# A change to a kernel

A Trainium2 kernel in raw Bass. Each change is traced through the code before it is run; then its result is given, and at the end why.

## The inputs

From the reference program:

~~~python
D_MODEL = 1024
BATCH = 1
SEQ = 256
DEPTH = 2
CONV_CH = D_MODEL // 2
CONV_WIDTH = 31
NSA_HEADS = 8
NSA_KV_HEADS = 2
HEAD_DIM = (D_MODEL // 2) // NSA_HEADS
CMP_BLOCK = 32
CMP_STRIDE = 16
CMP_HIDDEN = 256
SEL_BLOCK = 64
SEL_TOP_N = 16
WINDOW = 512
Q_BLOCK = 128
FORCE_SCORE = 1e4
SHORT_CONV_WIDTH = 3
MEM_LEN = 256
XA_HEADS = 4
XA_HEAD_DIM = D_MODEL // XA_HEADS
N_GROUPS = 4
EXPERTS_PER_GROUP = 8
N_EXPERTS = N_GROUPS * EXPERTS_PER_GROUP
EXPERT_HIDDEN = D_MODEL // 2
EXPERT_TOP_K = 2
DISPATCH_ROWS = 256
DN_ALPHA = (2 * DEPTH) ** 0.25
DN_BETA = (8 * DEPTH) ** -0.25
LN_EPS = 1e-5
NEG_INF = -1e30
KV_COLS = NSA_KV_HEADS * HEAD_DIM
EVEN_SPLIT_SIZES = (CONV_CH, CONV_CH, NSA_HEADS * HEAD_DIM, KV_COLS, KV_COLS, KV_COLS, KV_COLS, KV_COLS, KV_COLS, 3 * NSA_HEADS)
EVEN_IN_COLS = sum(EVEN_SPLIT_SIZES)
kernel_name = 'hybrid_conformer_nsa_shortconv_hmoe'
~~~

The reference program's inputs, by name, type and shape:

~~~text
x: float32 [1, 256, 1024]
mem: float32 [1, 256, 1024]
mem_wk: float32 [1024, 1024]
mem_wv: float32 [1024, 1024]
ev_w_in: float32 [1, 1024, 2328]
ev_conv_w: float32 [1, 31, 512]
ev_conv_b: float32 [1, 512]
ev_cnorm_g: float32 [1, 512]
ev_cnorm_b: float32 [1, 512]
ev_cmp_pe_k: float32 [1, 32, 64]
ev_cmp_w1_k: float32 [1, 2048, 256]
ev_cmp_w2_k: float32 [1, 256, 64]
ev_cmp_pe_v: float32 [1, 32, 64]
ev_cmp_w1_v: float32 [1, 2048, 256]
ev_cmp_w2_v: float32 [1, 256, 64]
ev_w_out: float32 [1, 1024, 1024]
od_w_in: float32 [1, 1024, 3072]
od_conv_w: float32 [1, 3, 1024]
od_w_out: float32 [1, 1024, 1024]
ln_mix_g: float32 [2, 1024]
ln_mix_b: float32 [2, 1024]
xa_wq: float32 [2, 1024, 1024]
xa_wo: float32 [2, 1024, 1024]
ln_xa_g: float32 [2, 1024]
ln_xa_b: float32 [2, 1024]
moe_wg: float32 [2, 1024, 4]
moe_bg: float32 [2, 4]
moe_we: float32 [2, 1024, 4, 8]
moe_be: float32 [2, 4, 8]
moe_w1: float32 [2, 32, 1024, 512]
moe_w3: float32 [2, 32, 1024, 512]
moe_w2: float32 [2, 32, 512, 1024]
ln_ffn_g: float32 [2, 1024]
ln_ffn_b: float32 [2, 1024]
~~~

## The kernel

This version passes the check below. Parts that the changes do not touch are left out, as marked.

~~~python
import math
from contextlib import ExitStack
import concourse.bass as bass
from concourse import mybir
F32 = mybir.dt.float32
BF16 = mybir.dt.bfloat16
U32 = mybir.dt.uint32
I32 = mybir.dt.int32
ACT = mybir.ActivationFunctionType
ALU = mybir.AluOpType
AX = mybir.AxisListType.X
P = 128
D = 1024
S = 256
TT = S // P
KC = D // P
DEPTH = 2
CONV_CH = D // 2
CC = CONV_CH // P
TAPS = 31
PAD = TAPS - 1
HEADS = 8
HD = (D // 2) // HEADS
CMP_STRIDE = 16
NCMP = (S - 32) // CMP_STRIDE + 1
XH = 4
# ... lines 27 to 48 left out
class Steps:
    def __init__(self, eng, sem):
        self.eng, self.sem, self.n = eng, sem, 0
    def mark(self, ins):
        ins.then_inc(self.sem, 1)
        self.n += 1
        return self.n
    def wait(self, n=None):
        self.eng.wait_ge(self.sem, self.n if n is None else n)
    def do(self, ins):
        self.mark(ins)
        self.wait()
def program(nc, T, out):
    ctx = ExitStack()
    with ctx:
        def sb(name, shape, dt=F32):
            return ctx.enter_context(nc.sbuf_tensor(name, shape, dt))
        def sem(name):
            return ctx.enter_context(nc.semaphore(name))
        ring = sb("ring", [P, RING, 4096])
        extra = []
        def views(name, *shapes):
            sizes = [math.prod(d) for d in shapes]
            region = sb(name, [P, max(4096, sum(sizes))])
            extra.append(region)
            found, at = [], 0
            for dims, n in zip(shapes, sizes):
                names = " ".join("abcd"[:len(dims)])
                found.append(region[:, at:at + n].rearrange(f"p ({names}) -> p {names}", **dict(zip("abcd", dims))))
                at += n
            return found
        qT, aT, kT, blocks = views("slot6", (CC, S), (CC, PAD + S), (2, 2 * S), (2, 16, 2, 16))
        prob, probT = views("slot7", (2, 2, 2 * S), (2, 2, TT, S))
        u, scr = prob[:, 1, 0, 0:S], probT[:, 1, 0, :, :]
        rows1, rows2 = u[:, 0:P], u[0:C_ALL, P:2 * P]
        x = sb("x", [P, TT, D])
        xT = sb("xT", [P, KC, S])
        memT, oT = views("slot8", (KC, S), (KC, S))
# ... lines 87 to 95 stand in the diff
        ghid, gtmp = probT[0:64, 0, 0, 0, :], probT[0:64, 0, 0, 1, :]
        gates = sb("gates", [P, TT, 24])
        stat = sb("stat", [P, 64])
        ident = sb("ident", [P, P])
        residual = sb("residual", [P, P])
        tri = sb("tri", [P, P])
# ... lines 102 to 175 left out
        consts_ready = sem("consts_ready")
        zero_ready = sem("zero_ready")
        masks16_ready = sem("masks16_ready")
        pool_step = sem("pool_step")
# ... lines 180 to 187 left out
        a_out = sem("a_out")
        z_ready = sem("z_ready")
        blocks_ready = sem("blocks_ready")
        gelu_tanh = sem("gelu_tanh")
        gelu_out = sem("gelu_out")
        neg_max = sem("neg_max")
        prob_ready = sem("prob_ready")
# ... lines 195 to 200 stand in the diff
        ln_rstd = sem("ln_rstd")
        n_ready = sem("n_ready")
        row_scale = [sem(f"row_scale{t}") for t in range(TT)]
        bank_stats = sem("bank_stats")
        act_plain = [sem(f"act_plain{t}") for t in range(TT)]
# ... lines 206 to 215 left out
        xa_done = sem("xa_done")
# ... lines 217 to 248 left out
        def claim(pe, key, bank=None):
            b = rotation[0] if bank is None else bank
            if bank is None:
                rotation[0] = (b + 1) % 8
            if fills[b]:
                pe.wait_ge(bank_drained[b], fills[b])
            fills[b] += 1
            bank_of[key] = (b, fills[b])
            return banks[b]
        def filled(ins, key):
            ins.then_inc(bank_filled[bank_of[key][0]], 1)
        def wait_filled(eng, key):
            b, n = bank_of[key]
            eng.wait_ge(bank_filled[b], n)
            return banks[b]
        def drained(ins, key):
            ins.then_inc(bank_drained[bank_of[key][0]], 1)
        def wait_drained(eng, key):
            b, n = bank_of[key]
            eng.wait_ge(bank_drained[b], n)
# ... lines 269 to 275 left out
        def _(sp):
# ... lines 277 to 307 left out
            sp.dma_start(gb[:, :, :], T["mem"][0].rearrange("(t p) d -> p t d", p=P)).then_inc(mem_loaded, 16)
# ... lines 309 to 412 left out
        def _(pe):
            mm = nc.tensor.matmul
# ... lines 415 to 429 left out
            def turned(key, src, t, warm=0):
                for h in range(2):
# ... lines 432 to 438 left out
                    for k in range(4):
                        cols_ = src[:, t, :].rearrange("p (q k) -> p k q", k=KC)[:, 4 * h + k, :]
                        ins = nc.tensor.transpose(ps[:, k * P:(k + 1) * P], cols_, ident[:, :])
                    filled(ins, (key, t, h))
# ... lines 443 to 456 left out
            def by_weight(fresh, wkey, c0, rhs, ps, last):
                w = slot(wkey)[:, 0:KC * last].rearrange("p (k n) -> p k n", k=KC)
                for k in AS_TURNED:
# ... lines 460 to 462 left out
                    ins = mm(ps, w[:, k, c0:c0 + P], rhs[:, k, :], start=(k == 4), stop=(k == 3))
                return ins
            def by_tile(i, wkey, c0, ps, t):
                w = slot(wkey)[:, 0:KC * 512].rearrange("p (k n) -> p k n", k=KC)
                for k in AS_TURNED:
# ... lines 468 to 474 stand in the diff
                    ws.append(slot(f"{name}{'ab'[h]}").rearrange("p (k n) -> p k n", k=KC))
                for t in range(TT):
# ... lines 477 to 482 stand in the diff
                            turned(("n", i), x, 0)
                    if t == 1:
                        signal_release(f"{name}a", ("f", i, 1, 0))
                        signal_release(f"{name}b", ("f", i, 1, 1))
            def signal_release(key, tile):
                b, n = bank_of[tile]
                pe.wait_ge(bank_filled[b], n)
                release(pe.nop(), key)
            pe.wait_ge(zero_ready, 1)
            pe.wait_ge(consts_ready, 1)
            transposed(("x",), x)
            wait_xT(("x",))
            for c in range(CC):
                ps = claim(pe, ("a", c))
# ... lines 497 to 503 left out
            for c in range(CC):
                filled(by_weight(None, "ag", c * P, xT, banks[bank_of[("a", c)][0]][:, S:2 * S], 512), ("a", c))
            signal_release("av", ("a", CC - 1))
            release(pe.nop(), "ag")
            pe.wait_ge(rows_loaded, 16 * 7)
            ps = claim(pe, ("cols",))
            nc.tensor.transpose(ps[:, 0:TAPS * CC], rows1[0:TAPS * CC, :], ident[0:TAPS * CC, 0:TAPS * CC])
# ... lines 511 to 544 left out
            for j in range(4):
# ... lines 546 to 554 left out
                if j == 2:
                    pe.wait_ge(consts_ready, 2)
# ... lines 557 to 570 left out
            for j in range(16):
                for b in range(2):
                    w = slot(f"c{b}").rearrange("p (j n) -> p j n", j=16)
                    at_ = 64 * (j % 2) + 32 * b
                    ins = mm(ps[at_:at_ + 32, 0:S], blocks[:, b, j, :, :].rearrange("p g n -> p (g n)"), w[:, j, :],
                             start=(j < 2), stop=(j >= 14))
            filled(ins, ("ch",))
            signal_release("c0", ("ch",))
            release(pe.nop(), "c1")
            SCORES, TURNED, MIXED = (0, 1, 2), (3, 4, 5, 6), 7
            def scores(c):
                rows = [slice(r * HD, (r + 1) * HD) for r in range(2)]
                keys = [kT[rows[r], c // 2, :].rearrange("p (b k) -> p b k", b=2) for r in range(2)]
                ps = claim(pe, ("s", c, 0), bank=SCORES[0])
                for r in range(2):
                    mm(ps[:, r * S:(r + 1) * S], qT[rows[r], c, 0:P], keys[r][:, :, 0:P], start=True, stop=False)
                    ins = mm(ps[:, r * S:(r + 1) * S], ident16[:, :], causal16[:, :].unsqueeze(1).to_broadcast([P, 2, P]),
# ... lines 588 to 591 left out
                filled(ins, ("s", c, 0))
                pss = [claim(pe, ("s", c, 1 + r), bank=SCORES[1 + r]) for r in range(2)]
                for r in range(2):
                    mm(pss[r][:, :], qT[rows[r], c, P:S], keys[r][:, :, :], start=True, stop=False)
                for r in range(2):
                    late = pss[r][:, :].rearrange("p (b k) -> p b k", b=2)[:, :, P:S]
                    filled(mm(late, ident16[:, :], causal16[:, :].unsqueeze(1).to_broadcast([P, 2, P]), start=False, stop=True),
                           ("s", c, 1 + r))
            def attend(c):
                ps = [claim(pe, ("pT", c, i), bank=TURNED[i]) for i in range(4)]
                pb = weights[c % 2]
# ... lines 603 to 611 stand in the diff
                    for b in range(2):
                        for kt in range(2):
                            ins = nc.tensor.transpose(ps[2 + r][:, (2 * b + kt) * P:(2 * b + kt + 1) * P],
                                                      pb[:, r, 1, b * S + kt * P:b * S + (kt + 1) * P], ident[:, :])
                    filled(ins, ("pT", c, 2 + r))
            def weigh(c):
                g = c // 2
                gg = slice(g * HD, (g + 1) * HD)
                ps = claim(pe, ("o", c), bank=MIXED)
# ... lines 621 to 633 stand in the diff
                ps = claim(pe, ("mv", t, h))
                for k in range(KC):
                    ins = mm(ps[:, :], memT[:, k, t * P:(t + 1) * P], w[:, k, :], start=(k == 0), stop=(k == KC - 1))
                filled(ins, ("mv", t, h))
            wait_loaded(pe, "mv0")
            memory_values(0, 0)
            pe.wait_ge(gelu_out, 1)
            ps = claim(pe, ("chT",))
            for c in range(2):
                ins = nc.tensor.transpose(ps[:, c * 64:(c + 1) * 64], ghid[:, c * P:(c + 1) * P], ident[0:64, 0:64])
            filled(ins, ("chT",))
            memory_values(1, 0)
            signal_release("mv0", ("mv", 1, 0))
            wait_drained(pe, ("chT",))
            pe.wait_ge(small_loaded, 16 * 8)
            ps = claim(pe, ("c2",))
            for g in range(2):
                for h in range(2):
# ... lines 652 to 660 stand in the diff
            memory_values(0, 1)
# ... lines 662 to 675 stand in the diff
            rotation[0] = 3
            memory_values(1, 1)
            signal_release("mv1", ("mv", 1, 1))
# ... lines 679 to 684 stand in the diff
                if c > 0:
                    weigh(c - 1)
# ... lines 687 to 695 stand in the diff
                        wait_loaded(pe, f"od_c{h}")
                        pss = [claim(pe, ("odc", 4 * h + c)) for c in range(4)]
                        for c in range(4):
                            if h == 0 and c == 0:
                                for t in range(TT):
                                    by_tile(2, "od_c0", 0, pss[0], t)
                            else:
                                by_weight(None, f"od_c{h}", c * P, xT, pss[c][:, 0:S], 512)
                        wait_loaded(pe, f"od_h{h}")
                        for c in range(4):
                            filled(by_weight(None, f"od_h{h}", c * P, xT, pss[c][:, S:2 * S], 512), ("odc", 4 * h + c))
                        wait_loaded(pe, f"od_b{h}")
                        for c in range(4):
                            ps = claim(pe, ("odb", 4 * h + c))
                            filled(by_weight(None, f"od_b{h}", c * P, xT, ps[:, 0:S], 512), ("odb", 4 * h + c))
# ... lines 711 to 719 stand in the diff
                    by_tile(3 * L, f"xq{L}0", c * P, early[0][:, c * S:(c + 1) * S], 0)
                turned(("n", 3 * L), x, 1)
                early.append(claim(pe, ("xq", L, 1)))
                by_tile(3 * L, f"xq{L}0", 2 * P, early[1][:, 0:S], 0)
                for c in range(2):
                    ins = by_tile(3 * L, f"xq{L}0", c * P, early[0][:, c * S:(c + 1) * S], 1)
                filled(ins, ("xq", L, 0))
                by_tile(3 * L, f"xq{L}0", 2 * P, early[1][:, 0:S], 1)
                filled(by_weight(None, f"xq{L}0", 3 * P, xT, early[1][:, S:2 * S], 512), ("xq", L, 1))
                signal_release(f"xq{L}0", ("xq", L, 1))
                def xqueries(j):
# ... lines 731 to 733 left out
                    ps = claim(pe, ("xq", L, j))
                    for c in range(2):
                        ins = by_weight(None, wkey, ((2 * j + c) % 4) * P, xT, ps[:, c * S:(c + 1) * S], 512)
                    filled(ins, ("xq", L, j))
                    if j % 2:
                        signal_release(wkey, ("xq", L, j))
                def xscores(h):
                    wait_drained(pe, ("xq", L, h))
                    ps = claim(pe, ("xs", L, h))
                    for t in range(TT):
                        for c in range(2):
                            ins = mm(ps[:, t * S:(t + 1) * S], qxT[:, 2 * h + c, t * P:(t + 1) * P],
                                     mem_kT[:, 2 * h + c, :], start=(c == 0), stop=(c == 1))
                    filled(ins, ("xs", L, h))
                def xattend(h):
                    pe.wait_ge(prob_ready, 2 * CC + L * XH + h + 1)
# ... lines 750 to 754 left out
                    filled(ins, ("xp", L, h))
                def xweigh(h):
                    wait_drained(pe, ("xp", L, h))
                    ps = claim(pe, ("xo", L, h))
                    for c in range(2):
                        for m in range(2):
                            ins = mm(ps[:, c * S:(c + 1) * S], mem_v[:, m, (2 * h + c) * P:(2 * h + c + 1) * P],
                                     probT[:, h % 2, 0, m, :], start=(m == 0), stop=(m == 1))
                    filled(ins, ("xo", L, h))
                if L == 0:
# ... lines 765 to 767 left out
                    pe.nop().then_inc(mem_computed, 1)
# ... lines 769 to 776 left out
                xattend(1)
                xweigh(0)
                xscores(3)
                xattend(2)
                xweigh(1)
# ... lines 782 to 791 stand in the diff
                    keep_warm(ps, warm)
                    for k in AS_TURNED:
                        fresh_part(3 * L + 1, k, t)
                        ins = mm(ps[:, 0:NG + NE], xT[:, k, t * P:(t + 1) * P], wr[:, L, k, :], start=(k == 4), stop=(k == 3))
                    filled(ins, ("lg", L, t))
# ... lines 797 to 799 left out
                acc = [claim(pe, ("f", 3 * L + 2, q), bank=q) for q in range(Q)]
                def start_sum(q, t):
                    n = D // Q
                    mm(acc[q][:, t * n:(t + 1) * n], residual[:, :], x[:, t, q * n:(q + 1) * n],
                       start=False, stop=False, skip_group_check=True)
                for q in range(Q):
                    mm(acc[q][:, :], zero16[:, :], zeros, start=True, stop=False, skip_group_check=True)
# ... lines 807 to 810 left out
                ps = claim(pe, ("pos", L))
                pe.wait_ge(bank_drained[7], fills[7])
                pe.wait_ge(mask_ready, TT * (L + 1))
                mm(ps[:, 0:NE], tri[:, :], mask[:, 0, :], start=True, stop=True)
                mm(ps[:, NE:2 * NE], tri[:, :], mask[:, 1, :], start=True, stop=False)
                filled(mm(ps[:, NE:2 * NE], ones[:, :], mask[:, 0, :], start=False, stop=True), ("pos", L))
# ... lines 817 to 873 left out
                mm(bY[0:1, 64 + NE:64 + 2 * NE], units_of[:, :], tri[0:NE, 0:NE], start=True, stop=True).then_inc(first_ready, 1)
                for q in range(1, Q):
                    start_sum(q, 1)
                def unit_hidden(s, ready, n):
                    pe.wait_ge(fam.gathered, n)
                    pe.wait_ge(loaded[s[0]], ready[0])
                    pe.wait_ge(loaded[s[1]], ready[1])
                    hidden(fam, s, xgT, *ready[3:])
                def unit_rest(s, ready, n):
# ... lines 883 to 888 left out
                    pe.wait_ge(loaded[s[2]], ready[2])
# ... lines 890 to 897 left out
                with nc.Fori(0, TURNS, engines=[pe.engine], head_slot={pe.engine: 0}) as i:
                    def expert(j):
                        m, first = load_units(pe, L, i * SETS + j)
                        s_, ready = moe_slots[L][j], ready_at(j, i)
# ... lines 902 to 934 left out
        def gain_bias(st, v, i, t, multiplied=None):
            st.wait(gain(st, v, i, t) if multiplied is None else multiplied)
            nc.vector.tensor_tensor(x[:, t, :], x[:, t, :], gb[:, 1, :], ALU.add).then_inc(x_ready[t], 1)
        def row_rstd(v, i, t, groups):
            nc.vector.bn_aggr(out=mv[:, t, :], in_=bn[:, t, 0:groups, :].rearrange("p a b -> p (a b)")).then_inc(ln_stats, 1)
        def to_xT(st, v, i, t):
# ... lines 941 to 946 left out
            drained(ins, (("n", i), t, 1))
        def norm_dve(st, v, i, between=None, behind=None):
            if i == 0:
                v.wait_ge(small_loaded, 16 * 8)
            def stats(t, h):
# ... lines 952 to 956 left out
                drained(nc.vector.scalar_tensor_tensor(out=xx, in0=xx, scalar=ALPHA, in1=ps[:, :], op0=ALU.mult, op1=ALU.add), key)
# ... lines 958 to 988 left out
        def moe_norm_dve(st, v, i):
# ... lines 990 to 1021 left out
            else:
                v.wait_ge(gb_loaded, 32 * (i + 1))
                for t in range(TT):
                    for done, h in enumerate((1, 0)):
# ... lines 1026 to 1028 left out
                        nc.vector.tensor_tensor(x[:, t, hh], x[:, t, hh], gb[:, 1, hh], ALU.add).then_inc(out_ready, 1)
                        if t + done == 0:
                            shifts(1)
        def moe_norm_act(a, i):
            L, n = i // 3, D // Q
            for t in range(TT):
                a.wait_ge(row_scale[t], L + 1)
                for done, q in enumerate(MOE_ORDER):
# ... lines 1037 to 1041 left out
                    ins = nc.scalar.activation(x[:, t, q * n:(q + 1) * n], ps[:, t * n:(t + 1) * n], ACT.Identity,
                                               scale=rstd[:, t, :], bias=shift[:, t, :])
# ... lines 1044 to 1048 left out
        def norm_act(a, i):
            for t in range(TT):
                ps = wait_filled(a, (("n", i), t, 0))
                for k in range(4):
                    ins = nc.scalar.activation(xT[:, k, t * P:(t + 1) * P], ps[:, k * P:(k + 1) * P], ACT.Identity,
                                               scale=lngT[:, i, 0, k:k + 1], bias=lngT[:, i, 1, k:k + 1])
                    if k < 3:
                        ins.then_inc(xT_by_act, 1)
                drained(ins, (("n", i), t, 0))
        @block.vector
        def _(v):
            st = Steps(v, dve_step)
            tt, ts, stt, cp = nc.vector.tensor_tensor, nc.vector.tensor_scalar, nc.vector.scalar_tensor_tensor, nc.vector.tensor_copy
# ... lines 1062 to 1067 left out
            for t in range(TT):
                for h in range(2):
                    if h:
                        ps = wait_filled(v, (("x",), t, h))
                        drained(cp(xT[:, 4 * h:4 * h + 4, t * P:(t + 1) * P], ps[:, :].rearrange("p (k s) -> p k s", k=4)), (("x",), t, h))
            for c in range(CC):
                v.wait_ge(sig_ready, c + 1)
                ps = banks[bank_of[("a", c)][0]]
                drained(stt(out=aT[:, c, PAD:PAD + S], in0=scr[:, c % 2, :], scalar=1.0, in1=ps[:, 0:S], op0=ALU.add, op1=ALU.mult), ("a", c))
            ps = wait_filled(v, ("cols",))
            ts(cw[:, 0:TAPS * CC], ps[:, 0:TAPS * CC], 0.5, None, ALU.mult)
            drained(cp(cols[:, :], ps[:, P:P + C_ALL]), ("cols",))
            wait_drained(v, ("cols",))
            for t in range(TT):
                ps = wait_filled(v, (("mem",), t, 1))
                drained(cp(memT[:, 4:8, t * P:(t + 1) * P], ps[:, :].rearrange("p (k s) -> p k s", k=4)), (("mem",), t, 1))
# ... lines 1084 to 1092 left out
            base = st.n
            for k in range(TAPS):
                for c in range(CC):
# ... lines 1096 to 1100 left out
                    st.wait(base + (k - 1) * CC + c + 1)
# ... lines 1102 to 1107 left out
                    if k < TAPS - 1:
                        st.mark(ins)
# ... lines 1110 to 1112 left out
            for c in range(CC):
                ins = tt(oT[:, c, :], oT[:, c, :], ps[:, 0:S], ALU.subtract)
                if c < CC - 1:
                    st.mark(ins)
            drained(ins, ("cmean",))
# ... lines 1118 to 1122 left out
            for c in range(CC):
                st.mark(tt(oT[:, c, :], oT[:, c, :], scr[:, 1, :], ALU.mult))
            st.wait()
            for c in range(CC):
                ts(oT[:, c, :], oT[:, c, :], cols[:, C_CG + c:C_CG + c + 1], cols[:, C_CN + c:C_CN + c + 1],
                   ALU.mult, ALU.add).then_inc(convn_ready, 1)
            for c in range(CC):
                v.wait_ge(convt_ready, c + 1)
                st.mark(stt(out=oT[:, c, :], in0=aT[:, c, PAD:PAD + S], scalar=1.0, in1=oT[:, c, :], op0=ALU.add, op1=ALU.mult))
# ... lines 1132 to 1137 stand in the diff
            st.do(tt(hh, hh, ps[64:128, 0:S], ALU.add))
            st.do(tt(gt, hh, hh, ALU.mult))
            st.do(ts(gt, gt, GELU_A, 1.0, ALU.mult, ALU.add))
            drained(tt(gt, gt, hh, ALU.mult), ("ch",))
            v.wait_ge(gelu_tanh, 1)
            stt(out=hh, in0=gt, scalar=1.0, in1=hh, op0=ALU.add, op1=ALU.mult).then_inc(gelu_out, 1)
            wait_drained(v, ("v", 0))
            wait_drained(v, ("v", 1))
            st.do(ts(gates[:, :, :], gates[:, :, :], 0.5, 0.5, ALU.mult, ALU.add))
            st.wait(zeros_set)
            v.wait_ge(consts_ready, 2)
            gv = gates[:, :, :].rearrange("p t (h b) -> p t h b", b=3)
            for r in range(2):
                ps = wait_filled(v, ("sc", r))
                for t in range(TT):
                    sv = ps[:, t * 64:(t + 1) * 64].rearrange("p (c n) -> p c n", n=16)[:, :, 0:NCMP]
                    pv = pc[:, t, :, :].rearrange("p (c r) n -> p r c n", r=2)[:, r, :, 0:NCMP]
                    ins = tt(pv, sv, cbias[:, t, 0:NCMP].unsqueeze(1).to_broadcast([P, CC, NCMP]), ALU.add)
                    if t == 0:
                        st.mark(ins)
                drained(ins, ("sc", r))
                wait_drained(v, ("sc", r))
            pcv = pc[:, :, :, 0:NCMP]
            mx = stat[:, 0:16].rearrange("p (t h) -> p t h", t=TT)
            sm = stat[:, 16:32].rearrange("p (t h) -> p t h", t=TT)
            st.do(nc.vector.tensor_reduce(mx, pcv, AX, ALU.max))
# ... lines 1164 to 1179 left out
            def soft_in(c):
                o = 32 + 16 * (c % 2)
                ps = wait_filled(v, ("s", c, 0))
                nc.vector.tensor_reduce(stat[:, o:o + 4], ps[:, :].rearrange("p (n k) -> p n k", n=4), AX, ALU.max, negate=True).then_inc(neg_max, 1)
                for r in range(2):
                    ps = wait_filled(v, ("s", c, 1 + r))
                    nc.vector.tensor_reduce(stat[:, o + 8 + 2 * r:o + 10 + 2 * r], ps[:, :].rearrange("p (b k) -> p b k", b=2),
                                            AX, ALU.max, negate=True).then_inc(neg_max, 1)
# ... lines 1188 to 1201 left out
            def evac_pU(c):
                ps = wait_filled(v, ("pT", c, 2))
                drained(cp(probT[:, 0, :, :, P:S], ps[:, :].rearrange("p (b k q) -> p b k q", b=2, k=2)), ("pT", c, 2))
# ... lines 1205 to 1211 left out
            for L in range(DEPTH):
                if L == 1:
                    st.do(nc.vector.memset(aT[:, 0:2, PAD - 2:PAD], 0.0))
                    for c in range(KC):
# ... lines 1216 to 1220 left out
                        drained(ts(u[:, :], ub[:, 2:2 + S], w[2], None, ALU.mult), ("odc", c))
# ... lines 1222 to 1224 left out
                        ps = wait_filled(v, ("odb", c))
                        drained(tt(oT[:, c, :], u[:, :], ps[:, 0:S], ALU.mult), ("odb", c))
                norm_dve(st, v, 3 * L)
                def x_in(h):
                    ps = wait_filled(v, ("xs", L, h))
                    o = 32 + 8 * (h % 2)
                    nc.vector.tensor_reduce(stat[:, o:o + 2], ps[:, :].rearrange("p (t k) -> p t k", t=2), AX, ALU.max, negate=True).then_inc(neg_max, 1)
# ... lines 1232 to 1239 left out
                for h in range(XH):
# ... lines 1241 to 1244 left out
                    drained(cp(probT[:, h % 2, 0, :, :], ps[:, :].rearrange("p (m s) -> p m s", m=2)), ("xp", L, h))
                fam = families[L]
                def group_logits(t):
# ... lines 1248 to 1251 left out
                    drained(tt(lg[:, t, :, :], ps[:, NG:NG + NE].rearrange("p (g e) -> p g e", g=NG),
# ... lines 1253 to 1264 left out
                def two_experts(t):
# ... lines 1266 to 1268 left out
                    tt(mask[:, t, :], e01[:, t, 0, :], e01[:, t, 1, :], ALU.add).then_inc(mask_ready, 1)
# ... lines 1270 to 1294 left out
                def silu_in(fam):
                    stt(out=glu, in0=th, scalar=1.0, in1=banks[5][0:P // 2, 0:S], op0=ALU.add, op1=ALU.mult).then_inc(fam.glu_done, 1)
# ... lines 1297 to 1313 left out
                drained(stt(out=place[:, :, :], in0=pv, scalar=1.0, in1=mask[:, :, :], op0=ALU.add, op1=ALU.mult), ("pos", L))
# ... lines 1315 to 1318 left out
                nc.vector.tensor_reduce(units_of[:, :], beyond[:, :], AX, ALU.add).then_inc(units_of_ready, 1)
# ... lines 1320 to 1325 left out
                cp(units[0:1, L, :, 0:NE], banks[7][0:1, 64:64 + 2 * NE].rearrange("p (f e) -> p f e", f=2)).then_inc(units_ready, 1)
# ... lines 1327 to 1362 left out
        def _(a):
            st = Steps(a, act_step)
            act, cp = nc.scalar.activation, nc.scalar.copy
            for t in range(TT):
                ps = wait_filled(a, (("x",), t, 0))
                drained(cp(xT[:, 0:4, t * P:(t + 1) * P], ps[:, :].rearrange("p (k s) -> p k s", k=4)), (("x",), t, 0))
            for c in range(CC):
# ... lines 1370 to 1372 left out
                act(scr[:, c % 2, :], ps[:, S:2 * S], ACT.Tanh, scale=0.5).then_inc(sig_ready, 1)
            for t in range(TT):
                ps = wait_filled(a, (("mem",), t, 0))
                drained(cp(memT[:, 0:4, t * P:(t + 1) * P], ps[:, :].rearrange("p (k s) -> p k s", k=4)), (("mem",), t, 0))
            a.wait_ge(consts_ready, 2)
            cp(causal16[:, :], causal[:, :])
            cp(ident16[:, :], ident[:, :]).then_inc(masks16_ready, 1)
            for j in range(2):
                ps = wait_filled(a, ("q", j))
                drained(nc.scalar.mul(qT[:, 2 * j:2 * j + 2, :], ps[:, :].rearrange("p (c s) -> p c s", c=2), HD ** -0.5), ("q", j))
            ps = wait_filled(a, ("z",))
            zp = ps[:, :].rearrange("p (b s) -> p b s", b=2)
            for g in range(2):
                gg = slice(g * HD, (g + 1) * HD)
                cp(z[0:HD, :, g, :], zp[gg, :, :]).then_inc(z_ready, 1)
                cp(z[HD:P, :, g, 0:S - 1], zp[gg, :, 1:S]).then_inc(z_ready, 1)
# ... lines 1389 to 1394 left out
            drained(ins, ("k",))
            for t in range(TT):
# ... lines 1397 to 1399 left out
                drained(ins, ("v", t))
            for j in range(4):
                ps = wait_filled(a, ("mk", j))
                drained(nc.scalar.mul(mem_kT[:, 2 * j:2 * j + 2, :], ps[:, :].rearrange("p (c s) -> p c s", c=2), (D // XH) ** -0.5), ("mk", j))
            ps = wait_filled(a, ("cvar",))
            drained(act(scr[:, 0, :], ps[:, 0:S], ACT.Sqrt, bias=eps[:, :]), ("cvar",))
            for c in range(CC):
                a.wait_ge(convn_ready, c + 1)
                act(aT[:, c, PAD:PAD + S], oT[:, c, :], ACT.Tanh, scale=0.5).then_inc(convt_ready, 1)
            wait_drained(a, ("ch",))
            act(gtmp, gtmp, ACT.Tanh, scale=GELU_B).then_inc(gelu_tanh, 1)
            def exps(c):
                o = 32 + 16 * (c % 2)
                pb = weights[c % 2]
                a.wait_ge(neg_max, 3 * c + 1)
                if c >= 2:
                    for i in range(4):
                        wait_filled(a, ("pT", c - 2, i))
# ... lines 1418 to 1421 left out
                for r in range(2):
                    for b in range(2):
                        k = 2 * r + b
                        ins = act(pb[:, r, 0, b * P:(b + 1) * P], ps[:, k * P:(k + 1) * P], ACT.Exp,
                                  bias=stat[:, o + k:o + k + 1], accum_out=stat[:, o + 4 + k:o + 5 + k])
                drained(ins, ("s", c, 0))
                for r in range(2):
                    a.wait_ge(neg_max, 3 * c + 2 + r)
                    ps = banks[bank_of[("s", c, 1 + r)][0]]
                    for b in range(2):
                        k = 8 + 2 * r + b
                        ins = act(pb[:, r, 1, b * S:(b + 1) * S], ps[:, b * S:(b + 1) * S], ACT.Exp,
                                  bias=stat[:, o + k:o + k + 1], accum_out=stat[:, o + 4 + k:o + 5 + k])
                    drained(ins, ("s", c, 1 + r))
# ... lines 1436 to 1443 stand in the diff
                ps = wait_filled(a, ("mv", t, h))
# ... lines 1445 to 1455 stand in the diff
            exps(0)
            evac_mv(1, 1)
# ... lines 1458 to 1463 stand in the diff
                evac_pT(c)
            ps = wait_filled(a, ("o", CC - 1))
            drained(cp(oT[:, 2 * CC - 1, :], ps[:, 0:S]), ("o", CC - 1))
            for L in range(DEPTH):
                if L == 1:
                    for c in range(KC):
# ... lines 1470 to 1472 left out
                        cp(scr[:, c % 2, :], ps[:, 0:S]).then_inc(od_c, 1)
# ... lines 1474 to 1476 left out
                def evac_xq(j):
                    ps = wait_filled(a, ("xq", L, j))
                    drained(cp(qxT[:, 2 * j:2 * j + 2, :], ps[:, :].rearrange("p (c s) -> p c s", c=2)), ("xq", L, j))
                def xexps(h):
                    o = 32 + 8 * (h % 2)
                    a.wait_ge(neg_max, 3 * CC + L * XH + h + 1)
# ... lines 1483 to 1486 left out
                    drained(act(prob[:, h % 2, 1, 0:S], ps[:, S:2 * S], ACT.Exp, bias=stat[:, o + 1:o + 2], accum_out=stat[:, o + 3:o + 4]), ("xs", L, h))
                def evac_xo(h):
                    ps = wait_filled(a, ("xo", L, h))
                    drained(cp(oT[:, 2 * h:2 * h + 2, :], ps[:, :].rearrange("p (c s) -> p c s", c=2)), ("xo", L, h))
# ... lines 1491 to 1510 left out
                def first_half(fam, n1):
                    a.wait_ge(fam.hid_done, n1)
                    act(th, banks[5][0:P // 2, 0:S], ACT.Tanh, scale=0.5).then_inc(fam.tanh_done, 1)
                def second_half(fam, n1, cb, yy):
                    a.wait_ge(fam.comb_done, n1)
                    cp(cb, banks[7][:, S:2 * S]).then_inc(fam.comb_ready, 1)
                    a.wait_ge(fam.y_done, n1)
                    cp(yy, banks[7][:, 0:D // Q]).then_inc(fam.y_ready, 1)
# ... lines 1519 to 1535 left out
        def _(g):
            st = Steps(g, pool_step)
            ms, sel = nc.gpsimd.memset, nc.gpsimd.affine_select
            st.do(ms(ident[:, :], 0.0))
            sel(out=ident[:, :], in_=ident[:, :], compare_op=ALU.not_equal, fill=1.0, base=0,
                pattern=[[-1, P]], channel_multiplier=1).then_inc(consts_ready, 1)
            g.wait_ge(consts_ready, 1)
            st.do(nc.gpsimd.tensor_scalar(residual[:, :], ident[:, :], ALPHA, None, ALU.mult))
# ... lines 1544 to 1546 left out
            small(w2c[:, 0, :, :], T["ev_cmp_w2_k"][0].rearrange("(h p) d -> p h d", p=P))
            small(w2c[:, 1, :, :], T["ev_cmp_w2_v"][0].rearrange("(h p) d -> p h d", p=P))
            for m in range(2):
                for s, n in enumerate(("ln_mix", "ln_xa", "ln_ffn")):
                    dst = lngT[:, :, m, :].rearrange("p (l s) k -> p s l k", s=3)[:, s, :, :]
                    g.dma_start(dst, T[f"{n}_{'gb'[m]}"].rearrange("l (p k) -> p l k", k=KC)).then_inc(small_loaded, 16)
            g.dma_start(rbias[:, :, 0:NG], T["moe_bg"].unsqueeze(0).to_broadcast([P, DEPTH, NG])).then_inc(bias_loaded, 16)
            g.dma_start(rbias[:, :, NG:NG + NE], T["moe_be"].rearrange("l g e -> l (g e)").unsqueeze(0).to_broadcast([P, DEPTH, NE])).then_inc(bias_loaded, 16)
            ms(ones[:, :], 1.0)
            ms(onesc[:, :], 1.0 / CONV_CH)
            ms(half[:, :], -0.5)
            ms(eps[:, :], EPS)
            nc.gpsimd.iota(iota[:, :], pattern=[[1, S + 1]], base=0, channel_multiplier=0, allow_small_or_imprecise_dtypes=True)
            for r_ in range(ROUNDS):
                ms(round_caps[:, r_:r_ + 1], float(r_ * CAP) if r_ else -1.0)
# ... lines 1562 to 1571 stand in the diff
            def load_gb(i):
                n = ("ln_mix", "ln_xa", "ln_ffn")[i % 3]
                for m in range(2):
                    g.dma_start(gb[:, m, :], T[f"{n}_{'gb'[m]}"][i // 3:i // 3 + 1, :].to_broadcast([P, D])).then_inc(gb_loaded, 16)
            def norm(i):
                for t in range(TT):
                    g.wait_ge(ln_stats, 2 * i + t + 1)
                    st.do(nc.gpsimd.tensor_scalar(vare[:, t, :], mv[:, t, 1:2], EPS, None, ALU.add))
# ... lines 1580 to 1589 left out
            for i in range(4):
                wait_filled(g, ("pT", CC - 1, i))
# ... lines 1592 to 1617 left out
~~~

## The check

Each version is built for the chip and then run in the instruction-level simulator with its race detector on. The run must end, and the outputs must be finite and agree with the reference within bounds. A version can fail by a data race, a semaphore race, a deadlock, NaN or inf, wrong values, a read of memory that it has not written, or a refusal by the build. The simulator fills memory that was never written with NaN and refuses most reads of bytes that still belong to an earlier tile.

## Change 1, to the kernel above

~~~diff
--- before.py
+++ after.py
@@ -87,9 +87,8 @@
         qxT = memT
         mem_kT, mem_v = views("spare", (KC, S), (TT, D))
         kept = nc.dram_tensor("mem_kept", [P, 4096], F32, kind="Internal").ap()
-        gb, v_sb, pc, pcT, k_cmpT, v_cmp, ghidT, w2c, causal, cmask, cbias = views(
-            "gains", (2, D), (TT, 2, P), (TT, HEADS, 16), (2, S), (2, 16), (2, HD), (2, 64), (2, 2, HD), (P,), (TT, 16), (TT, 16))
-        pcT, v_cmp = pcT[0:16, :, :], v_cmp[0:16, :, :]
+        gb, v_sb, pc, pcT, k_cmpT, v_cmp, ghidT, w2c, causal, cmask, cbias, of_head, of_side = views(
+            "gains", (2, D), (TT, 2, P), (TT, HEADS, 16), (S,), (2, 16), (2, HD), (2, 96), (2, 2, HD), (P,), (TT, 16), (TT, 16), (HEADS,), (2,))
         views("held", (4096,))
         weights = (prob, gb[:, :, :].rearrange("p r (t n) -> p r t n", t=2))
         z = prob[:, 0:1, :, :].rearrange("p o a (b s) -> p (o a) b s", b=2)
@@ -195,6 +194,7 @@
         cmax = sem("cmax")
         cexp = sem("cexp")
         cprob = sem("cprob")
+        sides_ready = sem("sides_ready")
         half_scored = sem("half_scored")
         od_c = sem("od_c")
         ln_stats = sem("ln_stats")
@@ -468,7 +468,7 @@
                     fresh_part(i, k, t)
                     ins = mm(ps[:, t * P:(t + 1) * P], w[:, k, c0:c0 + P], xT[:, k, t * P:(t + 1) * P], start=(k == 4), stop=(k == 3))
                 return ins
-            def out_projection(name, i):
+            def out_projection(name, i, ready):
                 ws = []
                 for h in range(2):
                     wait_loaded(pe, f"{name}{'ab'[h]}")
@@ -477,6 +477,8 @@
                     for h in range(2):
                         ps = claim(pe, ("f", i, t, h))
                         for k in range(KC):
+                            if t + h == 0:
+                                ready(k)
                             ins = mm(ps[:, :], oT[:, k, t * P:(t + 1) * P], ws[h][:, k, :], start=(k == 0), stop=(k == KC - 1))
                         filled(ins, ("f", i, t, h))
                         if t == 1 and h == 0:
@@ -603,9 +605,7 @@
                 pe.wait_ge(prob_ready, 2 * c + 1)
                 for r in range(2):
                     for b in range(2):
-                        nc.tensor.transpose(ps[r][:, b * P:(b + 1) * P], pb[:, r, 0, b * P:(b + 1) * P], ident[:, :])
-                    for t in range(TT):
-                        ins = nc.tensor.transpose(ps[r][0:16, (2 + t) * P:(3 + t) * P], pc[:, t, 2 * c + r, :], ident[:, :])
+                        ins = nc.tensor.transpose(ps[r][:, b * P:(b + 1) * P], pb[:, r, 0, b * P:(b + 1) * P], ident[:, :])
                     filled(ins, ("pT", c, r))
                 pe.wait_ge(prob_ready, 2 * c + 2)
                 for r in range(2):
@@ -621,13 +621,14 @@
                 po = [ps[r * HD:(r + 1) * HD, 0:S] for r in range(2)]
                 for i in range(4):
                     wait_drained(pe, ("pT", c, i))
+                wait_drained(pe, ("pcT",))
                 for b in range(2):
                     for r in range(2):
                         mm(po[r], v_sb[:, 0, b, gg], probT[:, r, b, 0, :], start=(b == 0), stop=False)
                     for r in range(2):
                         mm(po[r][:, P:S], v_sb[:, 1, b, gg], probT[:, r, b, 1, P:S], start=False, stop=False)
                 for r in range(2):
-                    ins = mm(po[r], v_cmp[0:NCMP, g, :], pcT[0:NCMP, r, :], start=False, stop=True)
+                    ins = mm(po[r], v_cmp[32 * c:32 * c + 32, r, :], pcT[32 * c:32 * c + 32, :], start=False, stop=True)
                 filled(ins, ("o", c))
             def memory_values(t, h):
                 w = slot(f"mv{h}").rearrange("p (k n) -> p k n", k=KC)
@@ -652,9 +653,9 @@
                     for r in range(2):
                         mm(ps[r * HD:(r + 1) * HD, g * 16:g * 16 + NCMP], w2c[:, 0, h, :],
                            ghidT[:, h, g * 16:g * 16 + NCMP], start=(h == 0), stop=(h == 1))
-            for g in range(2):
-                for h in range(2):
-                    ins = mm(ps[0:NCMP, 64 + g * HD:64 + (g + 1) * HD], ghidT[:, h, 32 + g * 16:32 + g * 16 + NCMP],
+            for h in range(2):
+                for c in range(CC):
+                    ins = mm(ps[32 * c:32 * c + 32, 64:64 + HD], ghidT[:, h, 32 + 32 * (c // 2):64 + 32 * (c // 2)],
                              w2c[:, 1, h, :], start=(h == 0), stop=(h == 1))
             filled(ins, ("c2",))
             wait_loaded(pe, "mv1")
@@ -662,14 +663,15 @@
             for j in range(2):
                 wait_drained(pe, ("q", j))
             wait_drained(pe, ("c2",))
-            for r in range(2):
-                ps = claim(pe, ("sc", r))
-                rr = slice(r * HD, (r + 1) * HD)
-                for t in range(TT):
-                    for c in range(CC):
-                        ins = mm(ps[:, (t * CC + c) * 16:(t * CC + c) * 16 + NCMP], qT[rr, c, t * P:(t + 1) * P],
+            pss = [claim(pe, ("sc", r)) for r in range(2)]
+            for t in range(TT):
+                for c in range(CC):
+                    for r in range(2):
+                        rr = slice(r * HD, (r + 1) * HD)
+                        ins = mm(pss[r][:, (t * CC + c) * 16:(t * CC + c) * 16 + NCMP], qT[rr, c, t * P:(t + 1) * P],
                                  k_cmpT[rr, c // 2, 0:NCMP], start=True, stop=True)
-                filled(ins, ("sc", r))
+                        if t == TT - 1 and c == CC - 1:
+                            filled(ins, ("sc", r))
             wait_drained(pe, ("k",))
             pe.wait_ge(masks16_ready, 1)
             scores(0)
@@ -679,6 +681,10 @@
             for t in range(TT):
                 wait_drained(pe, ("v", t))
             pe.wait_ge(cprob, 1)
+            ps = claim(pe, ("pcT",), bank=MIXED)
+            for t in range(TT):
+                ins = nc.tensor.transpose(ps[:, t * P:(t + 1) * P], pc[:, t, :, :].rearrange("p h n -> p (h n)"), ident[:, :])
+            filled(ins, ("pcT",))
             for c in range(CC):
                 if c + 1 < CC:
                     scores(c + 1)
@@ -687,9 +693,13 @@
                 attend(c)
             weigh(CC - 1)
             rotation[0] = 0
-            pe.wait_ge(a_out, CC)
-            for c in range(CC):
-                wait_drained(pe, ("o", c))
+            def mixed_first(k):
+                if k < CC:
+                    pe.wait_ge(a_out, k + 1)
+                else:
+                    wait_drained(pe, ("o", k - CC))
+            def mixed_second(k):
+                wait_drained(pe, ("odb", k))
             for L in range(DEPTH):
                 if L == 1:
                     for h in range(2):
@@ -711,9 +721,7 @@
                         signal_release(f"od_c{h}", ("odb", 4 * h + 3))
                         release(pe.nop(), f"od_h{h}")
                         release(pe.nop(), f"od_b{h}")
-                    for c in range(KC):
-                        wait_drained(pe, ("odb", c))
-                out_projection(f"wo_mix{L}", 3 * L)
+                out_projection(f"wo_mix{L}", 3 * L, (mixed_first, mixed_second)[L])
                 wait_loaded(pe, f"xq{L}0")
                 early = [claim(pe, ("xq", L, 0))]
                 for c in range(2):
@@ -782,10 +790,12 @@
                 xattend(3)
                 xweigh(2)
                 xweigh(3)
-                for h in range(XH):
-                    wait_drained(pe, ("xo", L, h))
-                pe.nop().then_inc(xa_done, 1)
-                out_projection(f"xo{L}", 3 * L + 1)
+                def attended(k):
+                    if k % 2 == 0:
+                        wait_drained(pe, ("xo", L, k // 2))
+                    if k == KC - 2:
+                        pe.nop().then_inc(xa_done, 1)
+                out_projection(f"xo{L}", 3 * L + 1, attended)
                 def logits(t, warm=0):
                     pe.wait_ge(router_loaded, 16 * 2 * DEPTH)
                     ps = claim(pe, ("lg", L, t))
@@ -1132,6 +1142,8 @@
             st.wait()
             for c in range(CC):
                 ts(oT[:, c, :], oT[:, c, :], 0.5, None, ALU.mult).then_inc(a_out, 1)
+            v.wait_ge(consts_ready, 2)
+            nc.vector.tensor_reduce(of_side[:, :], of_head[:, :].rearrange("p (c r) -> p r c", r=2), AX, ALU.add).then_inc(sides_ready, 1)
             ps = wait_filled(v, ("ch",))
             hh, gt = ghid, gtmp
             st.do(cp(hh, ps[0:64, 0:S]))
@@ -1436,8 +1448,7 @@
             def evac_pT(c):
                 for r in range(2):
                     ps = wait_filled(a, ("pT", c, r))
-                    st.mark(cp(probT[:, r, :, 0, 0:P], ps[:, 0:2 * P].rearrange("p (b q) -> p b q", b=2)))
-                    drained(cp(pcT[:, r, :], ps[0:16, 2 * P:4 * P]), ("pT", c, r))
+                    drained(cp(probT[:, r, :, 0, 0:P], ps[:, 0:2 * P].rearrange("p (b q) -> p b q", b=2)), ("pT", c, r))
                 ps = wait_filled(a, ("pT", c, 3))
                 drained(cp(probT[:, 1, :, :, P:S], ps[:, :].rearrange("p (b k q) -> p b k q", b=2, k=2)), ("pT", c, 3))
             def evac_mv(t, h):
@@ -1445,11 +1456,19 @@
                 drained(cp(mem_v[:, t, h * 512:(h + 1) * 512], ps[:, :]), ("mv", t, h))
             evac_mv(0, 0)
             ps = wait_filled(a, ("chT",))
-            drained(cp(ghidT[:, :, :], ps[:, 0:P].rearrange("p (c n) -> p c n", c=2)), ("chT",))
+            chT = ps[:, 0:P].rearrange("p (c n) -> p c n", c=2)
+            cp(ghidT[:, :, 0:32], chT[:, :, 0:32])
+            for r in range(2):
+                ins = cp(ghidT[:, :, 32:96].rearrange("p c (g r n) -> p c g r n", g=2, r=2)[:, :, :, r, :],
+                         chT[:, :, 32:64].rearrange("p c (g n) -> p c g n", g=2))
+            drained(ins, ("chT",))
             evac_mv(1, 0)
             ps = wait_filled(a, ("c2",))
             nc.scalar.mul(k_cmpT[:, :, 0:NCMP], ps[:, 0:32].rearrange("p (g n) -> p g n", g=2)[:, :, 0:NCMP], 0.5)
-            drained(nc.scalar.mul(v_cmp[0:NCMP, :, :], ps[0:NCMP, 64:64 + 2 * HD].rearrange("p (g n) -> p g n", g=2), 0.5), ("c2",))
+            a.wait_ge(sides_ready, 1)
+            for r in range(2):
+                ins = act(v_cmp[:, r, :], ps[:, 64:64 + HD], ACT.Identity, scale=of_side[:, r:r + 1])
+            drained(ins, ("c2",))
             evac_mv(0, 1)
             a.wait_ge(cmax, 1)
             act(pc[:, :, :, 0:NCMP], pc[:, :, :, 0:NCMP], ACT.Exp).then_inc(cexp, 1)
@@ -1458,6 +1477,9 @@
             for c in range(CC):
                 if c + 1 < CC:
                     exps(c + 1)
+                if c == 0:
+                    ps = wait_filled(a, ("pcT",))
+                    drained(cp(pcT[:, :], ps[:, 0:S]), ("pcT",))
                 if c > 0:
                     ps = wait_filled(a, ("o", c - 1))
                     drained(cp(oT[:, CC + c - 1, :], ps[:, 0:S]), ("o", c - 1))
@@ -1562,10 +1584,13 @@
             ms(units[:, :, :, NE:NE + 1], 0)
             ms(tri[:, :], 1.0)
             ms(causal[:, :], 0.0)
+            ms(of_head[:, :], 0.5)
             ms(cmask[:, :, :], 1.0)
             st.do(ms(cbias[:, :, :], 0.0))
             sel(out=tri[:, :], in_=tri[:, :], compare_op=ALU.is_gt, fill=0.0, base=0, pattern=[[1, P]], channel_multiplier=-1)
             sel(out=causal[:, :], in_=causal[:, :], compare_op=ALU.is_ge, fill=NEG, base=0, pattern=[[-1, P]], channel_multiplier=1)
+            st.do(sel(out=of_head[:, :], in_=of_head[:, :], compare_op=ALU.is_ge, fill=0.0, base=0, pattern=[[-16, HEADS]], channel_multiplier=1))
+            sel(out=of_head[:, :], in_=of_head[:, :], compare_op=ALU.is_ge, fill=0.0, base=15, pattern=[[16, HEADS]], channel_multiplier=-1)
             pat = [[P, TT], [-CMP_STRIDE, 16]]
             sel(out=cmask[:, :, :], in_=cmask[:, :, :], compare_op=ALU.is_ge, fill=0.0, base=-31, pattern=pat, channel_multiplier=1)
             sel(out=cbias[:, :, :], in_=cbias[:, :, :], compare_op=ALU.is_ge, fill=NEG, base=-31, pattern=pat, channel_multiplier=1).then_inc(consts_ready, 1)
~~~

### Trace

1. Inventory, in diff order.
- Views: `pcT` (2,S)→(S,), `ghidT` (2,64)→(2,96), new `of_head` (8), `of_side` (2); the 16-partition narrowing goes.
- New semaphore `sides_ready`.
- `out_projection` takes `ready(k)`, called only at t=0, h=0.
- `attend`: the `pc` transposes leave banks 3 and 4.
- `weigh`: a wait on `("pcT",)`, 32-row operands at 32c.
- c2: value outputs in four 32-partition blocks.
- sc: both banks claimed first, r innermost.
- PE: two `pc` transposes in bank 7.
- Waits on `a_out`, `o`, `odb`, `xo` move inside the projection; `xa_done` moves too.
- DVE: a reduce to `of_side`.
- ACT: one copy and one mark fewer in `evac_pT`; three ghidT copies; scaled `v_cmp`; `pcT` evacuation.
- Pool: one memset, two selects.

2. Space. Old elements: 2048+512+256+512+32+128+128+256+128+32+32 = 4064. New: 4064-256+64+10 = 3882. Both fit under `max(4096, ...)`, so the region does not grow. `weights[1]` covers only `gb`, the first 2048 elements, so no new view lies under it.

3. Head masks. The first select keeps p-16h >= 0, the second keeps 15-p+16h >= 0. p=0 gives h=0; p=37 gives h=2; p=127 gives h=7; the kept value is 0.5. Is the memset complete before the first select? `st.do(ms(cbias...))` follows it on Pool and waits; each core runs its share in order, and completion needs all eight. The first select is itself `st.do`, so the second reads finished data. The second select precedes the cbias select that raises `consts_ready` to 2 on the same queue.

4. `of_side`. DVE waits `consts_ready` 2 and reduces [P,2,4] to [P,2] with `sides_ready`. p=37 (h=2) gives side 0 = 0.5, side 1 = 0. ACT waits `sides_ready` 1 before using the scale. Can the DVE wait close a cycle? Pool reaches 2 by its own selects in the printed lines, and ACT already needs 2 before draining `("q", j)`. No printed Pool wait there depends on DVE.

5. ghidT. chT is [P,2,64]. Columns 0:32 are copied directly; 32:96 viewed as (g 2, r 2, n 16) has 64 elements, and each r slice [P,2,2,16] matches the source [P,2,2,16]. Both r trips write all of 32:96. The drain increment sits on the third copy; the Trainium skill's PSUM page calls the ScalarE queue strict FIFO, and engine-attached updates fire on completion, so the first two are covered.

6. c2 outputs. lhsT is `ghidT[:, h, 32:64]` for c=0,1 and 64:96 for c=2,3: K=128, M=32, output partitions 0, 32, 64, 96. Does a start clear an open sum? At h=0 each c starts in its own quadrant; at h=1 each accumulates there. The earlier key groups in columns 0:32 are already finished, and start clears bits, not data. All 128 partitions of columns 64:128 are written before ACT reads them.

7. Row mapping. `pc[:, t, :, :]` flattens to 128 columns, row = 16h+n. Heads 2c and 2c+1 fill rows 32c to 32c+31. `v_cmp[:, r, :]` is half the value for parity r and zero for the other. For c=3, r=1: rows 96:128, non-zero at 112:128, head 7, group 1. The 0.5 replaces the removed multiply. Correct values.

8. Row n=15 now enters the sum, where it used to be cut by `0:NCMP`. Is it finite and zero? `pc` column 15 was already read by the old transpose, and `st.wait(zeros_set)` stands directly before the `pc` writes, which touch only 0:15; the memset itself is left out. The value side comes from `ghid` row 15 of each group, whose source lines are left out too; it already passed through GELU and through a K=64 transpose against the identity. A zero there in pc times a finite value adds nothing. This stays a small remaining risk of NaN or wrong values.

9. Legality in `weigh`. Both operands start at 32c, so row tile 0, 32, 64 or 96, all listed by the Trainium skill's TensorE page. Outputs start at 0 and 64. Do different row tiles meet in one bank and quadrant? The two r matmuls share row tile 32c and differ in quadrants; the next c claims bank 7 only after its drain. The preceding K=128 matmuls use all rows of the array, as they did before the formerly K=15 one. No pair of distinct small row tiles shares the bank without that drain between them.

10. sc reorder. r=0 reads rows 0:64 into one bank, r=1 rows 64:128 into another, so concurrent row tiles write separate banks. At t=1, c=3 each bank is filled once by its last matmul. The claim order is unchanged; their predecessors drain without needing these outputs.

11. Bank 7 counts. `claim(("pcT",), bank=MIXED)` waits for the last user of bank 7. By then `cprob` has passed, so ACT has gone through c2 and mv(0,1) and DVE through both sc banks; mv(1,1), still pending, is in bank 3. PE: pcT, scores(1), attend(0), scores(2), then weigh(0). ACT: exps(0), evac_mv(1,1), exps(1), pcT copy, evac_pT(0). exps(1) needs scores(1), which PE issues before anything needing the pcT drain. `("o",0)` then waits one drain more, which that copy supplies. No cycle. `pcT` is written once and never overwritten in these loops.

12. Removed copy in `evac_pT`. The dropped `st.mark`, which sat on the `probT` copy, counted both the semaphore and `st.n`, so a later relative wait would still agree. The drain now sits on the sole `probT` copy. ACT still waits for `("o", c-1)` before `evac_pT(c)`, protecting `probT`.

13. Mixed projection, L=0. k=0 waits `a_out` 1, k=3 waits 4; k=4 waits o(0), k=7 waits o(3). DVE raises `a_out` in c order as oT[:,c] finishes. Later tiles follow k=7. L=1: k waits odb(k), whose drain is the DVE write of oT[:,k]. The f claim now precedes these waits, but it needs only older drains, which neither engine ties to f.

14. `xa_done`. k=0,2,4,6 wait xo(0..3); then at k=6 the nop increments. A nop does not wait for matmuls, but xo(3) drained shows all attention matmuls done, the same guarantee as before; the projection's own reads were never covered. Could the xo loads wait behind `xa_done`? `wait_loaded` for both now precedes the increment. The SP load order is left out, so this cannot be closed on the page; a load of xo queued behind that wait would hang. Weights needed immediately after attention would naturally be queued ahead of the loads that reuse its buffers.

15. Weighing. No printed line gives a certain fault. The riskiest new access is the 32-row `v_cmp`/`pcT` matmul with its n=15 rows, closed by the `zeros_set` wait and the older read of column 15, only by inference. Second is the later `xa_done`, with hang as its form. The forecast is a pass.

Verdict before the run: it passes the check (chance of passing: 82 in 100).

### Result

The version passed the check. It also gave the right result on a Trainium2 chip.

## Why change 1 passed

A near version failed with a data race:

~~~text
RaceCondition: Single-core race (core 0)
READ(gains) without proper synchronization with prior op WRITE(gains) which is Pool instruction #40, but this READ is only synchronized with Pool instructions through #37.
Prior Instruction I-6174 :  PL TensorScalarAffineSelect out=[dt.float32@gains_set+3872:[[4096, 128], [1, 8]]] in=[R[Pool_zero], dt.float32@gains_set+3872:[[4096, 128], [1, 8]]] base=0 pattern=[[-16, 8]] channel_multiplier=1 compare_op=AluOpType.is_ge fill_value=nan 
[cut]
~~~

From that version to this one:

~~~diff
--- before.py
+++ after.py
@@ -1590,6 +1590,6 @@
             sel(out=tri[:, :], in_=tri[:, :], compare_op=ALU.is_gt, fill=0.0, base=0, pattern=[[1, P]], channel_multiplier=-1)
             sel(out=causal[:, :], in_=causal[:, :], compare_op=ALU.is_ge, fill=NEG, base=0, pattern=[[-1, P]], channel_multiplier=1)
-            sel(out=of_head[:, :], in_=of_head[:, :], compare_op=ALU.is_ge, fill=0.0, base=0, pattern=[[-16, HEADS]], channel_multiplier=1)
-            st.do(sel(out=of_head[:, :], in_=of_head[:, :], compare_op=ALU.is_ge, fill=0.0, base=15, pattern=[[16, HEADS]], channel_multiplier=-1))
+            st.do(sel(out=of_head[:, :], in_=of_head[:, :], compare_op=ALU.is_ge, fill=0.0, base=0, pattern=[[-16, HEADS]], channel_multiplier=1))
+            sel(out=of_head[:, :], in_=of_head[:, :], compare_op=ALU.is_ge, fill=0.0, base=15, pattern=[[16, HEADS]], channel_multiplier=-1)
             pat = [[P, TT], [-CMP_STRIDE, 16]]
             sel(out=cmask[:, :, :], in_=cmask[:, :, :], compare_op=ALU.is_ge, fill=0.0, base=-31, pattern=pat, channel_multiplier=1)
~~~

The easiest place to break is the pair of selects that build `of_head` in place: the second reads what the first has just written. The passing version wraps the first in `st.do(...)`, which marks `pool_step` and waits, so the second reads finished data. The second needs no wait of its own. The select on `cbias` follows it on Pool and raises `consts_ready` to 2, which DVE awaits before reducing into `of_side`.

The near version put `st.do` around the second select instead. Its message names the earlier write: `base=0 pattern=[[-16, 8]]` at `gains_set+3872`. That is the first select by its base and pattern, and the buffer is `of_head`, since the views before `of_head` sum to 3872 elements. It is Pool instruction #40, while the read is synchronized only through #37. Counting back over the `causal` and `tri` selects, #37 is likely the waited `cbias` memset. The reader is cut; it is likely the second select.

The rule, from the message, is that the checker wants a wait or an explicit drain between a Pool write and a later Pool read of the same bytes; queue order does not count. The Trainium skill's GPSIMD page demands a wait only where a different core wrote the partitions. Both selects start at partition 0, so the cores match; the near version's result on a chip is not run.

The trace in hindsight. The forecast was right. Step 3 decided it: "The first select is itself `st.do`, so the second reads finished data", with the second select carried by `consts_ready` 2. Step 15 ranked other accesses as riskier, though the near version broke at the pair of step 3. Recounted: 4064 and 3882 elements, `of_head` at 3872, quadrants at 32c, `xa_done` at k=6. Step 8 rested on left-out lines for row 15 of `pc` and `ghid`, and step 14 on the unseen load order; the run settles both in the simulator, and the correct chip result agrees with it.

To carry over. Where two in-place Pool selects build one mask, check that the wait stands between them, after the first. Then check separately that a later signal on the queue covers the second for readers on other engines.
